# A change to a kernel

A Trainium2 kernel in Tile for eight cores. Each change is traced through the code before it is run; then its result is given, and at the end why.

## The reference

~~~python
import math
import jax, jax.numpy as jnp
from jax import lax
import numpy as np
D_MODEL = 2048
BATCH = 1
SEQ = 256
DEPTH = 1
GRID_W = 64
CTX_LEN = 256
CONV_WIDTH = D_MODEL // 2
CONV_TAPS = 3
N_DIFF_HEADS = 8
DIFF_HEAD_DIM = 64
ATTN_WIDTH = N_DIFF_HEADS * 2 * DIFF_HEAD_DIM
ROPE_THETA = 10000.0
AXIS_ROT = DIFF_HEAD_DIM // 2
Q_BLOCK = 128
RMS_EPS = 1e-6
QK_SCALE = DIFF_HEAD_DIM ** -0.5
A_OFF = 0
Q_OFF = A_OFF + 4 * CONV_WIDTH
K_OFF = Q_OFF + ATTN_WIDTH
V_OFF = K_OFF + ATTN_WIDTH
ZB_OFF = V_OFF + ATTN_WIDTH
G_OFF = ZB_OFF + ATTN_WIDTH
PROJ_COLS = G_OFF + 2 * D_MODEL
kernel_name = "hybrid_shortconv_diffattn_dit_block"
def _rms(x):
    xf = x.astype(jnp.float32)
    return (xf * lax.rsqrt(jnp.mean(xf * xf, axis=-1, keepdims=True) + RMS_EPS)).astype(x.dtype)
def _axial_rope_tables(n_tokens, dtype):
    rows = n_tokens // GRID_W
    row = jnp.repeat(jnp.arange(rows, dtype=jnp.float32), GRID_W)
    col = jnp.tile(jnp.arange(GRID_W, dtype=jnp.float32), rows)
    inv_freq = ROPE_THETA ** (-jnp.arange(0, AXIS_ROT, 2, dtype=jnp.float32) / AXIS_ROT)
    ang_r = row[:, None] * inv_freq
    ang_c = col[:, None] * inv_freq
    ang = jnp.concatenate([ang_r, ang_r, ang_c, ang_c], axis=-1)
    return jnp.cos(ang).astype(dtype), jnp.sin(ang).astype(dtype)
def _rotate_half(y):
    y1, y2 = jnp.split(y, 2, axis=-1)
    return jnp.concatenate([-y2, y1], axis=-1)
def _apply_axial_rope(t, cos, sin):
    tr, tc = jnp.split(t, 2, axis=-1)
    rot = jnp.concatenate([_rotate_half(tr), _rotate_half(tc)], axis=-1)
    return t * cos[:, None, None, :] + rot * sin[:, None, None, :]
def _heads_qk(t):
    return t.reshape(t.shape[0], t.shape[1], N_DIFF_HEADS, 2, DIFF_HEAD_DIM)
def _heads_v(t):
    return t.reshape(t.shape[0], t.shape[1], N_DIFF_HEADS, 2 * DIFF_HEAD_DIM)
def _diff_softmax_mix(q, k, v, lam):
    s = jnp.einsum("bqhcd,bkhcd->bchqk", q, k).astype(jnp.float32)
    p = jax.nn.softmax(s, axis=-1)
    a = p[:, 0] - lam * p[:, 1]
    return jnp.einsum("bhqk,bkhe->bqhe", a.astype(v.dtype), v)
def _latent_diff_attention(q, k_lat, v_lat, k_ctx, v_ctx, lam):
    b, s = q.shape[0], q.shape[1]
    k = jnp.concatenate([k_lat, k_ctx], axis=1)
    v = jnp.concatenate([v_lat, v_ctx], axis=1)
    n_blk = s // Q_BLOCK
    q_blocks = q.reshape(b, n_blk, Q_BLOCK, N_DIFF_HEADS, 2, DIFF_HEAD_DIM).transpose(1, 0, 2, 3, 4, 5)
    out = lax.map(lambda qb: _diff_softmax_mix(qb, k, v, lam), q_blocks)
    return out.transpose(1, 0, 2, 3, 4).reshape(b, s, N_DIFF_HEADS, 2 * DIFF_HEAD_DIM)
def _short_conv_branch(p_a, conv_w, w_out_a):
    xa, gb, gc, za = jnp.split(p_a, 4, axis=-1)
    u = gc * xa
    up = jnp.pad(u, ((0, 0), (1, 1), (0, 0)))
    y = conv_w[0] * up[:, :-2] + conv_w[1] * up[:, 1:-1] + conv_w[2] * up[:, 2:]
    return (gb * y * jax.nn.silu(za)) @ w_out_a
def _diff_attn_out(o, zb, subln_w, lam_init, w_out_b):
    o = _rms(o) * subln_w * (1.0 - lam_init)
    o = o.reshape(o.shape[0], o.shape[1], ATTN_WIDTH)
    return (o * jax.nn.silu(zb)) @ w_out_b
def _merge(y_a, y_b, p_g, w_o):
    g_a, g_b = jnp.split(jax.nn.sigmoid(p_g), 2, axis=-1)
    return (g_a * y_a + g_b * y_b) @ w_o
def setup_float32(seed: int = 0) -> dict:
    key = jax.random.key(0)
    ks = jax.random.split(key, 14)
    f32 = jnp.float32
    x = jax.random.normal(ks[0], (BATCH, SEQ, D_MODEL), f32)
    c = jax.random.normal(ks[1], (BATCH, D_MODEL), f32)
    ctx = jax.random.normal(ks[2], (BATCH, CTX_LEN, D_MODEL), f32)
    c_ctx = jax.random.normal(ks[3], (D_MODEL,), f32)
    w_ada = jax.random.normal(ks[4], (DEPTH, D_MODEL, 3 * D_MODEL), f32) * (0.5 * D_MODEL ** -0.5)
    b_ada = jax.random.normal(ks[5], (DEPTH, 3 * D_MODEL), f32) * 0.01
    w_in = jax.random.normal(ks[6], (DEPTH, D_MODEL, PROJ_COLS), f32) * (D_MODEL ** -0.5)
    conv_w = jax.random.normal(ks[7], (DEPTH, CONV_TAPS, CONV_WIDTH), f32) * (CONV_TAPS ** -0.5)
    diff_lambda = jax.random.normal(ks[8], (DEPTH, 4, DIFF_HEAD_DIM), f32) * 0.1
    subln_w = 1.0 + 0.01 * jax.random.normal(ks[9], (DEPTH, 2 * DIFF_HEAD_DIM), f32)
    w_out_a = jax.random.normal(ks[10], (DEPTH, CONV_WIDTH, D_MODEL), f32) * (CONV_WIDTH ** -0.5)
    w_out_b = jax.random.normal(ks[11], (DEPTH, ATTN_WIDTH, D_MODEL), f32) * (ATTN_WIDTH ** -0.5)
    w_o = jax.random.normal(ks[12], (DEPTH, D_MODEL, D_MODEL), f32) * (D_MODEL ** -0.5)
    final_norm_w = 1.0 + 0.01 * jax.random.normal(ks[13], (D_MODEL,), f32)
    return {"x": x, "c": c, "ctx": ctx, "c_ctx": c_ctx, "w_ada": w_ada, "b_ada": b_ada,
            "w_in": w_in, "conv_w": conv_w, "diff_lambda": diff_lambda, "subln_w": subln_w,
            "w_out_a": w_out_a, "w_out_b": w_out_b, "w_o": w_o, "final_norm_w": final_norm_w}
def reference_float32(x, c, ctx, c_ctx, w_ada, b_ada, w_in, conv_w, diff_lambda, subln_w,
              w_out_a, w_out_b, w_o, final_norm_w):
    cos, sin = _axial_rope_tables(x.shape[1], x.dtype)
    for l in range(DEPTH):
        lam_init = 0.8 - 0.6 * math.exp(-0.3 * l)
        dl = diff_lambda[l].astype(jnp.float32)
        lam = jnp.exp(jnp.sum(dl[0] * dl[1])) - jnp.exp(jnp.sum(dl[2] * dl[3])) + lam_init
        shift, scale, gate = jnp.split(jax.nn.silu(c) @ w_ada[l] + b_ada[l], 3, axis=-1)
        c_shift, c_scale, c_gate = jnp.split(jax.nn.silu(c_ctx) @ w_ada[l] + b_ada[l], 3, axis=-1)
        h = _rms(x) * (1.0 + scale[:, None]) + shift[:, None]
        hc = _rms(ctx) * (1.0 + c_scale) + c_shift
        if l + 1 < DEPTH:
            pc = hc @ w_in[l]
            q_c = _heads_qk(pc[..., Q_OFF:K_OFF]) * QK_SCALE
            k_c = _heads_qk(pc[..., K_OFF:V_OFF])
            v_c = _heads_v(pc[..., V_OFF:ZB_OFF])
            o_c = _diff_softmax_mix(q_c, k_c, v_c, lam)
            y_ac = _short_conv_branch(pc[..., A_OFF:Q_OFF], conv_w[l], w_out_a[l])
            y_bc = _diff_attn_out(o_c, pc[..., ZB_OFF:G_OFF], subln_w[l], lam_init, w_out_b[l])
            ctx_next = ctx + c_gate * _merge(y_ac, y_bc, pc[..., G_OFF:], w_o[l])
        else:
            pkv = hc @ w_in[l][:, K_OFF:ZB_OFF]
            k_c = _heads_qk(pkv[..., :ATTN_WIDTH])
            v_c = _heads_v(pkv[..., ATTN_WIDTH:])
            ctx_next = ctx
        p = h @ w_in[l]
        q = _apply_axial_rope(_heads_qk(p[..., Q_OFF:K_OFF]), cos, sin) * QK_SCALE
        k = _apply_axial_rope(_heads_qk(p[..., K_OFF:V_OFF]), cos, sin)
        v = _heads_v(p[..., V_OFF:ZB_OFF])
        o = _latent_diff_attention(q, k, v, k_c, v_c, lam)
        y_a = _short_conv_branch(p[..., A_OFF:Q_OFF], conv_w[l], w_out_a[l])
        y_b = _diff_attn_out(o, p[..., ZB_OFF:G_OFF], subln_w[l], lam_init, w_out_b[l])
        x = x + gate[:, None] * _merge(y_a, y_b, p[..., G_OFF:], w_o[l])
        ctx = ctx_next
    return _rms(x) * final_norm_w
_drawn_inputs = setup_float32
def setup_float32(seed=0):
    import zlib
    import numpy as np
    out = dict(_drawn_inputs(seed))
    spreads = {}
    factors = {'b_ada': 7.352, 'diff_lambda': 8.0, 'subln_w': 8.0, 'final_norm_w': 5.563}
    for name, (base, spread) in spreads.items():
        noise = np.random.default_rng([zlib.crc32(name.encode()), seed]).standard_normal(out[name].shape)
        drawn = base * np.exp(spread * noise) if base else spread * noise
        out[name] = __import__('jax').numpy.asarray(drawn.astype(out[name].dtype))
    for name, factor in factors.items():
        out[name] = (out[name] * factor).astype(out[name].dtype)
    return out
def setup_inputs():
    return {k: jnp.asarray(v).astype(jnp.bfloat16) for k, v in setup_float32(0).items()}
def reference(**inputs):
    out = reference_float32(**{k: v.astype(jnp.float32) for k, v in inputs.items()})
    return jax.tree.map(lambda v: v.astype(jnp.bfloat16), out)
~~~

## The kernel

This version passes the check below. Lines that stand in the diff are not repeated here, as marked.

~~~python
import math
# ... lines 2 to 7 stand in the diff
T = 256
CW = 1024
Q_OFF = 4096
K_OFF = 5120
V_OFF = 6144
ZB_OFF = 7168
G_OFF = 8192
# ... lines 15 to 20 stand in the diff
    rows = T // 64
    row = np.repeat(np.arange(rows, dtype=np.float32), 64)
    col = np.tile(np.arange(64, dtype=np.float32), rows)
    inv = (10000.0 ** (-np.arange(0, 32, 2, dtype=np.float32) / 32)).astype(np.float32)
    ar, ac = row[:, None] * inv, col[:, None] * inv
    ang = np.concatenate([ar, ar, ac, ac], axis=-1)
    cos, sin = np.cos(ang).T, np.sin(ang).T
    cos = np.concatenate([cos, cos], 0)
    sin = np.concatenate([sin, sin], 0)
    rot = np.zeros((P, P), np.float32)
    for m in range(P):
        base, j = m // 32 * 32, m % 32
        if j < 16:
# ... lines 34 to 51 stand in the diff
        tc.psum_pool(name="pss", bufs=1) as pss,
# ... lines 53 to 126 stand in the diff
        ub_e = tl("ub_e", [P, 8, T])
        m_m = [tl(f"m_m{i}", [P, T]) for i in range(2)]
        m_e = [tl(f"m_e{i}", [P, 8, T]) for i in range(2)]
        z_m = [tl(f"z_m{i}", [P, 256]) for i in range(2)]
# ... lines 131 to 282 stand in the diff
                o1 = tl(f"o1{qt}", [P, 128], f32)
# ... lines 284 to 347 stand in the diff
~~~

## The check

Each version is built for the chip and then run in the instruction-level simulator with its race detector on. The run must end, and the outputs must be finite and agree with the reference within bounds. A version can fail by a data race, a semaphore race, a deadlock, NaN or inf, wrong values, a read of memory that it has not written, or a refusal by the build. The simulator fills memory that was never written with NaN and refuses most reads of bytes that still belong to an earlier tile. Tile gives a tile its slot at its first write; tiles of one tag take their slots in the order in which the code first writes them, while other ready work may be reordered; a deadlock over slots is found when the kernel is built.

## Change 1, to the kernel above

~~~diff
--- before.py
+++ after.py
@@ -2,6 +2,8 @@
 import numpy as np
 import concourse.bass as bass
 from concourse import mybir
+from concourse.kernels.custom_comms.operand import DstId, remote_transfer
+from concourse.libnrt import PhysicalAddress, get_dma_mask_from_physical, logical_to_physical_core_id
 P = 128
 D = 2048
 KT = 16
@@ -15,6 +17,8 @@
 EPS = 1e-6
 LAM_INIT = 0.8 - 0.6 * math.exp(0.0)
 QK = 64 ** -0.5
+LAG = 4
+WARM0, WARM1, WARM2 = 6, 6, 6
 def input_shard_spec():
     return {}
 def _tables():
@@ -34,18 +38,33 @@
             rot[base + j + 16, m] = -1.0
         else:
             rot[base + j - 16, m] = 1.0
-    return np.concatenate([cos, sin, rot, np.eye(P, dtype=np.float32)], 1).astype(mybir.dt.np(mybir.dt.bfloat16))
+    cos, sin, ones = cos, sin, np.ones((P, P), np.float32)
+    return np.concatenate([cos, sin, rot, np.eye(P, dtype=np.float32), ones], 1).astype(mybir.dt.np(mybir.dt.bfloat16))
+def _block_sum():
+    k = np.arange(P)
+    return (k[:, None] % 32 == k[None, :] % 32).astype(np.float32)
+def _peers(arm):
+    node = arm.node_id_4 & 1
+    base = arm.logical - arm.logical % 8
+    return [logical_to_physical_core_id(base + r, node) for r in range(8)], arm.logical % 8
+def _engines(src, dst, n, taken=0):
+    free = get_dma_mask_from_physical(src, dst) & ~taken
+    mine = [e for e in range(15, -1, -1) if free >> e & 1][:n]
+    assert len(mine) == n
+    return sum(1 << e for e in mine)
 def kernel(tc, ins, outs):
     nc = tc.nc
-    bf, f32 = mybir.dt.bfloat16, mybir.dt.float32
+    bf, f32, i32 = mybir.dt.bfloat16, mybir.dt.float32, mybir.dt.int32
     A = mybir.AluOpType
     F = mybir.ActivationFunctionType
+    E = mybir.EngineType
     X = mybir.AxisListType.X
     out = outs[0]
     w_in, w_ada, w_o = ins["w_in"][0], ins["w_ada"][0], ins["w_o"][0]
     w_oa, w_ob = ins["w_out_a"][0], ins["w_out_b"][0]
-    V, S, G, SY = nc.vector, nc.scalar, nc.gpsimd, nc.sync
+    V, S, G, SY, TE = nc.vector, nc.scalar, nc.gpsimd, nc.sync, nc.tensor
     table = nc.inline_tensor(_tables(), name="rope_tab")
+    table32 = nc.inline_tensor(_block_sum(), name="blk_tab")
     with (
         tc.sbuf_pool(name="sb", bufs=1) as sb,
         tc.psum_pool(name="pmm", bufs=4) as pmm,
@@ -53,74 +72,96 @@
         tc.psum_pool(name="ptr", bufs=2) as ptr,
     ):
         pid = SY.partition_id()
+        pid_s = S.partition_id()
         def tl(name, shape, dt=bf, tag=None):
             return sb.tile(shape, dt, name=name, tag=tag or name)
         def mm_tile():
             return pmm.tile([P, 512], f32, name="mm")
-        i32 = mybir.dt.int32
-        def rsqrt(t):
-            shape = list(t.shape)
-            y = sb.tile(shape, f32, name="rsq_y", bufs=2)
-            a = sb.tile(shape, f32, name="rsq_a", bufs=2)
-            V.tensor_scalar(y[:].bitcast(i32), t[:].bitcast(i32), 1, None, A.logical_shift_right)
-            V.tensor_scalar(y[:].bitcast(i32), y[:].bitcast(i32), -1.0, float(0x5F3759DF), A.mult, A.add)
-            for it in range(3):
-                V.tensor_tensor(a[:], y[:], y[:], A.mult)
-                V.tensor_tensor(a[:], a[:], t[:], A.mult)
-                V.tensor_scalar(a[:], a[:], -0.5, 1.5, A.mult, A.add)
-                V.tensor_tensor(t[:] if it == 2 else y[:], y[:], a[:], A.mult)
+        def tr_tile():
+            return ptr.tile([P, 1024], bf, name="tr")
+        def rsqrt16(m, name):
+            a = tl(name + "_a", [P, 1], f32)
+            y = tl(name + "_y", [P, 1], f32)
+            V.tensor_scalar(y[:].bitcast(i32), m.bitcast(i32), -0.5, float(0x5F3759DF), A.mult, A.add)
+            V.scalar_tensor_tensor(a[:], y[:], m, y[:], A.mult, A.mult)
+            V.tensor_scalar(y[:], a[:], -3.0, y[:], A.add, A.mult)
+            V.scalar_tensor_tensor(a[:], y[:], m, y[:], A.mult, A.mult)
+            V.tensor_scalar(y[:], a[:], -12.0, y[:], A.add, A.mult)
+            return y
+        bulk = []
+        def load(dst, src):
+            ins_ = SY.dma_start(out=dst, in_=src)
+            if len(bulk) >= LAG:
+                tc.add_manual_dep(ins_.ins, bulk[-LAG].ins.name,
+                                  mybir.DependencyInfo(mybir.DependencyClass.Sync, mybir.DependencyReason.DATA),
+                                  reason="bounded DMA queue")
+            bulk.append(ins_)
+            return ins_
+        xs = tl("xs", [P, 512])
+        cs = tl("cs", [P, 512])
         cin = tl("cin", [P, 2, KT])
         S.dma_start(out=cin[:, 0], in_=ins["c"][0].rearrange("(p k) -> p k", p=P))
         S.dma_start(out=cin[:, 1], in_=ins["c_ctx"][:].rearrange("(p k) -> p k", p=P))
-        tab = tl("tab", [P, 768])
+        for c in range(4):
+            SY.dma_start(out=xs[32 * c:32 * c + 32], in_=ins["x"][0, bass.ds(pid * 32, 32), c * 512:(c + 1) * 512])
+        tab = tl("tab", [P, 896])
+        blk = tl("blk", [P, P], f32)
         S.dma_start(out=tab[:], in_=table[:, :])
-        cosT, sinT, rot, ident = tab[:, 0:256], tab[:, 256:512], tab[:, 512:640], tab[:, 640:768]
+        S.dma_start(out=blk[:], in_=table32[:, :])
+        cosT, sinT, rot, ident, onesq = tab[:, 0:256], tab[:, 256:512], tab[:, 512:640], tab[:, 640:768], tab[:, 768:896]
+        ones = onesq[0:1, :]
         row = tl("row", [1, 256 + 128 + 256 + 768])
         dl_r, sub_r, fw_r, b_r = row[:, 0:256], row[:, 256:384], row[:, 384:640], row[:, 640:1408]
+        S.dma_start(out=b_r.rearrange("o (s c) -> o s c", s=3),
+                    in_=ins["b_ada"][:].rearrange("o (s c) -> o s c", s=3)[:, :, bass.ds(pid_s * 256, 256)])
+        for c in range(4):
+            S.dma_start(out=cs[32 * c:32 * c + 32], in_=ins["ctx"][0, bass.ds(pid_s * 32, 32), c * 512:(c + 1) * 512])
         S.dma_start(out=dl_r, in_=ins["diff_lambda"].rearrange("l a b -> l (a b)"))
         S.dma_start(out=sub_r, in_=ins["subln_w"][:, :])
-        xs = tl("xs", [64, D], tag="b2")
-        SY.dma_start(out=xs[0:32], in_=ins["x"][0, bass.ds(pid * 32, 32), :])
-        SY.dma_start(out=xs[32:64], in_=ins["ctx"][0, bass.ds(pid * 32, 32), :])
-        wada = tl("wada", [P, KT, 768])
+        S.dma_start(out=fw_r, in_=ins["final_norm_w"][:].unsqueeze(0)[:, bass.ds(pid_s * 256, 256)])
+        cw = tl("cw", [3, P])
+        S.dma_start(out=cw[:], in_=ins["conv_w"][0][:, bass.ds(pid_s * 128, 128)])
+        wada = tl("wada", [P, 3, KT, 256])
         wav = w_ada.rearrange("(p k) c -> p k c", p=P)
-        for s, off in ((0, 2048), (1, 0)):
-            for h in range(2):
-                SY.dma_start(out=wada[:, 8 * h:8 * h + 8, s * 256:(s + 1) * 256],
-                             in_=wav[:, 8 * h:8 * h + 8, bass.ds(pid * 256 + off, 256)])
-        for s, off in ((0, 2048), (1, 0), (2, 4096)):
-            SY.dma_start(out=b_r[:, s * 256:(s + 1) * 256], in_=ins["b_ada"][:, bass.ds(pid * 256 + off, 256)])
-        SY.dma_start(out=fw_r, in_=ins["final_norm_w"][:].unsqueeze(0)[:, bass.ds(pid * 256, 256)])
-        cw = tl("cw", [3, P])
-        SY.dma_start(out=cw[:], in_=ins["conv_w"][0][:, bass.ds(pid * 128, 128)])
+        def load_ada(s):
+            off = (2048, 0, 4096)[s]
+            for q in range(4):
+                load(wada[:, s, 4 * q:4 * q + 4], wav[:, 4 * q:4 * q + 4, bass.ds(pid * 256 + off, 256)])
+        load_ada(0)
+        load_ada(1)
         wiv = w_in.rearrange("(k p) c -> p k c", p=P)
-        names = ["q", "k", "v", "gc", "xa", "za", "gb", "zb"]
-        offs = dict(q=Q_OFF, k=K_OFF, v=V_OFF, zb=ZB_OFF, xa=0, gb=1024, gc=2048, za=3072)
-        wsec = {}
-        for n in names:
-            wsec[n] = tl("w_" + n, [P, KT, 128])
-            for h in range(2):
-                SY.dma_start(out=wsec[n][:, 8 * h:8 * h + 8], in_=wiv[:, 8 * h:8 * h + 8, bass.ds(pid * 128 + offs[n], 128)])
+        par, pair = pid & 1, pid >> 1
+        sec_off = [(Q_OFF, ZB_OFF), (K_OFF, V_OFF), (0, 1024), (2048, 3072)]
+        wsec = []
+        for i, (e, o) in enumerate(sec_off):
+            w = tl(f"w_s{i}", [P, KT, 256])
+            for q in range(4):
+                load(w[:, 4 * q:4 * q + 4], wiv[:, 4 * q:4 * q + 4, bass.ds(pair * 256 + par * (o - e) + e, 256)])
+            wsec.append(w)
         wg = tl("wg", [P, 2, KT, 256])
         for s in range(2):
-            for h in range(4):
-                SY.dma_start(out=wg[:, s, 4 * h:4 * h + 4], in_=wiv[:, 4 * h:4 * h + 4, bass.ds(pid * 256 + G_OFF + s * D, 256)])
+            for q in range(4):
+                load(wg[:, s, 4 * q:4 * q + 4], wiv[:, 4 * q:4 * q + 4, bass.ds(pid * 256 + G_OFF + s * D, 256)])
+        load_ada(2)
+        wo = tl("wo", [P, KT, 256])
+        for q in range(4):
+            load(wo[:, 4 * q:4 * q + 4], w_o.rearrange("(k p) c -> p k c", p=P)[:, 4 * q:4 * q + 4, bass.ds(pid * 256, 256)])
         wout = tl("wout", [P, 2, 8, 256])
         for s, w in ((0, w_oa), (1, w_ob)):
-            SY.dma_start(out=wout[:, s], in_=w.rearrange("(k p) c -> p k c", p=P)[:, :, bass.ds(pid * 256, 256)])
-        for h in range(2):
-            SY.dma_start(out=wada[:, 8 * h:8 * h + 8, 512:768], in_=wav[:, 8 * h:8 * h + 8, bass.ds(pid * 256 + 4096, 256)])
-        wo = tl("wo", [P, KT, 256])
-        for h in range(2):
-            SY.dma_start(out=wo[:, 8 * h:8 * h + 8], in_=w_o.rearrange("(k p) c -> p k c", p=P)[:, 8 * h:8 * h + 8, bass.ds(pid * 256, 256)])
+            for q in range(2):
+                load(wout[:, s, 4 * q:4 * q + 4], w.rearrange("(k p) c -> p k c", p=P)[:, 4 * q:4 * q + 4, bass.ds(pid * 256, 256)])
         xres = tl("xres", [P, 2, 256])
-        SY.dma_start(out=xres[:], in_=ins["x"][0].rearrange("(t p) c -> p t c", p=P)[:, :, bass.ds(pid * 256, 256)])
+        load(xres[:], ins["x"][0].rearrange("(t p) c -> p t c", p=P)[:, :, bass.ds(pid * 256, 256)])
         mod_m = tl("mod_m", [P, 8], f32)
         mod_e = tl("mod_e", [P, 8, 8], f32)
-        xn_m = tl("xn_m", [P, KT, 32])
-        xn_e = tl("xn_e", [P, 8, KT * 32])
+        xn_m = [tl(f"xn_m{i}", [P, 8, 32]) for i in range(2)]
+        xn_e = [tl(f"xn_e{i}", [P, 8, 256]) for i in range(2)]
         cn_m = tl("cn_m", [P, KT, 32])
         cn_e = tl("cn_e", [P, 8, KT * 32])
+        e1 = tl("e1", [P, 2, 768])
+        e2 = tl("e2", [P, 2, 512])
+        d1 = tl("d1", [P, 2, 768])
+        d2 = tl("d2", [P, 2, 512])
         ua_m = tl("ua_m", [P, T])
         ua_e = tl("ua_e", [P, 8, T])
         ub_m = tl("ub_m", [P, T])
@@ -131,152 +172,193 @@
         z_e = [tl(f"z_e{i}", [P, 8, 256]) for i in range(2)]
         s_m = [tl(f"s_m{i}", [P, 1], f32) for i in range(2)]
         s_e = [tl(f"s_e{i}", [P, 8, 1], f32) for i in range(2)]
-        shared = [*s_e, mod_e, xn_e, cn_e, ua_e, ub_e, *m_e, *z_e]
-        ones = tl("ones", [1, 128])
-        V.memset(ones[:], 1.0)
-        with tc.collective(replica_groups=[list(range(8))], shared_outs=[t[:] for t in shared], sems=11) as cc:
+        shared = [mod_e, *xn_e, cn_e, d1, d2, ua_e, ub_e, *m_e, *z_e, *s_e]
+        for t in z_e:
+            G.memset(t[:], 0.0)
+        with (
+            tc.collective(replica_groups=[list(range(8))], shared_outs=[t[:] for t in shared], sems=14) as cc,
+            tc.manual_schedule(engines={E.PE}),
+        ):
             sems = iter(cc.sems)
             def gather(dst, src):
                 s = next(sems)
                 inc = cc.remote_dma_broadcast_einops(dst, src, remote_sem=s, repeat="R p f -> S p R f")
                 cc.wait_inc(s, inc, acquire=[dst])
-            sq = tl("sq", [64, D], tag="b0")
-            ss = tl("ss", [64, 2], f32)
-            S.activation(sq[:, 0:1024], xs[:, 0:1024], F.Square, accum_out=ss[:, 0:1])
-            V.scalar_tensor_tensor(sq[:, 1024:], xs[:, 1024:], 1.0, xs[:, 1024:], A.mult, A.mult, accum_out=ss[:, 1:2])
-            rs = tl("rs", [64, 1], f32)
-            V.tensor_tensor(rs[:], ss[:, 0:1], ss[:, 1:2], A.add)
-            V.tensor_scalar(rs[:], rs[:], 1.0 / D, EPS, A.mult, A.add)
-            rsqrt(rs)
-            xn = tl("xn", [64, D], tag="b1")
-            V.tensor_scalar(xn[:], xs[:], rs[:], None, A.mult)
-            for h in range(2):
-                pt = ptr.tile([P, 1024], bf, name="tr")
-                for i in range(8):
-                    ko = h * 8 + i
-                    nc.tensor.transpose(pt[:, i * 64:(i + 1) * 64], xn[:, ko * 128:(ko + 1) * 128], ident[0:64, 0:64])
-                pv = pt[:, 0:512].rearrange("p (k t) -> p k t", t=64)
-                V.tensor_copy(xn_m[:, 8 * h:8 * h + 8, :], pv[:, :, 0:32])
-                S.copy(cn_m[:, 8 * h:8 * h + 8, :], pv[:, :, 32:64])
-            gather(xn_e[:], xn_m[:].rearrange("p k t -> p (k t)"))
-            gather(cn_e[:], cn_m[:].rearrange("p k t -> p (k t)"))
+            def pair_swap(dst, src):
+                s = next(sems)
+                for arm in tc.SwitchCoreId([E.Pool], n=256):
+                    phys, me = _peers(arm)
+                    taken, transfers = 0, []
+                    for t in range(2):
+                        to = phys[me - me % 2 + t]
+                        mask = _engines(arm.pa.phys, to, 8, taken)
+                        taken |= mask
+                        pa = PhysicalAddress.from_phys(to)
+                        transfers.append(remote_transfer(dst_ids=[DstId(rid=arm.pa.rid, pnc=pa.pnc)], dma_engine_mask=mask,
+                                                         remote_sem=s.sem, src=src[:, t], dst=dst[:, me % 2]))
+                    cc.remote_dma_fused(transfers)
+                cc.wait_inc(s, 16, acquire=[dst[:]])
+            def to_rank0(dst, src):
+                s = next(sems)
+                for arm in tc.SwitchCoreId([E.Pool], n=256):
+                    phys, me = _peers(arm)
+                    mask = _engines(arm.pa.phys, phys[0], 8)
+                    cc.remote_dma(dst[:, me], src[:], remote_sem=s, pid=PhysicalAddress.from_phys(phys[0]).pnc,
+                                  routing_id=arm.pa.rid, dma_engine_mask=mask)
+                    if me == 0:
+                        cc.wait_inc(s, 64, acquire=[dst[:]])
+            def own_rows(src, name, outs_):
+                sq = tl(name + "_sq", [P, 512])
+                ss = tl(name + "_ss", [P, 2], f32)
+                S.activation(sq[:], src[:], F.Square, accum_out=ss[:, 0:1])
+                p = mm_tile()
+                TE.matmul(p[:, 0:1], blk[:], ss[:, 0:1], start=True, stop=True)
+                V.tensor_scalar(ss[:, 1:2], p[:, 0:1], 1.0 / D, EPS, A.mult, A.add)
+                y = rsqrt16(ss[:, 1:2], name)
+                n = tl(name + "_n", [P, 512])
+                V.tensor_scalar(n[:], src[:], y[:], 1.0 / 16, A.mult, A.mult)
+                pt = tr_tile()
+                for j in range(4):
+                    TE.transpose(pt[:, j * 128:(j + 1) * 128], n[:, j * 128:(j + 1) * 128], ident)
+                pv = pt[:, 0:512].rearrange("p (j c t) -> p c j t", j=4, c=4)
+                return pv
             th = tl("th_c", [P, 2, KT], f32)
             S.activation(th[:], cin[:], F.Tanh, scale=0.5)
             sc_f = tl("sc_f", [P, 2, KT], f32)
             V.scalar_tensor_tensor(sc_f[:], th[:], 1.0, cin[:], A.add, A.mult)
             sc = tl("sc", [P, KT, 2])
             V.tensor_scalar(sc[:].rearrange("p k c -> p c k"), sc_f[:], 0.5, None, A.mult)
+            def warm(n):
+                p = mm_tile()
+                for i in range(n):
+                    TE.matmul(p[:, 0:256], ident, tab[:, 0:256], start=True, stop=True)
+            warm(WARM0)
+            pv = own_rows(xs, "xo", None)
+            for i in range(2):
+                V.tensor_copy(xn_m[i][:].rearrange("p (c j) t -> p c j t", c=2), pv[:, 2 * i:2 * i + 2])
+                gather(xn_e[i][:], xn_m[i][:].rearrange("p k t -> p (k t)"))
+            warm(WARM1)
             pa = mm_tile()
-            for s in range(2):
+            def ada_cols(p, s, cols):
                 for t in range(2):
-                    o = pa[:, (s * 2 + t) * 2:(s * 2 + t) * 2 + 2]
-                    nc.tensor.matmul(o, b_r[:, s * 256 + t * 128:s * 256 + t * 128 + 128], ones[:, 0:2], start=True, stop=False)
+                    o = p[:, (s * 2 + t) * 2:(s * 2 + t) * 2 + 2]
+                    TE.matmul(o, b_r[:, (1 - s) * 256 + t * 128:(1 - s) * 256 + t * 128 + 128], ones[:, 0:2], start=True, stop=False)
                     for k in range(KT):
-                        nc.tensor.matmul(o, wada[:, k, s * 256 + t * 128:s * 256 + t * 128 + 128], sc[:, k, :], start=False, stop=(k == KT - 1))
+                        TE.matmul(o, wada[:, s, k, t * 128:t * 128 + 128], sc[:, k, :], start=False, stop=(k == KT - 1))
+            ada_cols(pa, 0, None)
             V.tensor_scalar(mod_m[:, 0:4], pa[:, 0:4], 1.0, None, A.add)
+            warm(WARM2)
+            cv = own_rows(cs, "co", None)
+            S.copy(cn_m[:].rearrange("p (c j) t -> p c j t", c=4), cv)
+            ada_cols(pa, 1, None)
             V.tensor_copy(mod_m[:, 4:8], pa[:, 4:8])
             gather(mod_e[:], mod_m[:])
+            gather(cn_e[:], cn_m[:].rearrange("p k t -> p (k t)"))
             h = [tl(f"h{k}", [P, 512]) for k in range(KT)]
-            for w, src in ((0, xn_e), (1, cn_e)):
-                for k in range(KT):
-                    r, t = k // 2, k % 2
-                    V.tensor_scalar(h[k][:, w * 256:(w + 1) * 256].rearrange("p (r t) -> p r t", r=8),
-                                    src[:, :, k * 32:(k + 1) * 32],
-                                    mod_e[:, r, t * 2 + w:t * 2 + w + 1], mod_e[:, r, 4 + t * 2 + w:4 + t * 2 + w + 1],
-                                    A.mult, A.add)
+            def modulate(k, w, src):
+                r, t = k // 2, k % 2
+                V.tensor_scalar(h[k][:, w * 256:(w + 1) * 256].rearrange("p (r t) -> p r t", r=8), src,
+                                mod_e[:, r, t * 2 + w:t * 2 + w + 1], mod_e[:, r, 4 + t * 2 + w:4 + t * 2 + w + 1],
+                                A.mult, A.add)
+            for k in range(KT):
+                modulate(k, 0, xn_e[k // 8][:, :, k % 8 * 32:(k % 8 + 1) * 32])
+            for k in range(KT):
+                modulate(k, 1, cn_e[:, :, k * 32:(k + 1) * 32])
             pc = mm_tile()
-            nc.tensor.matmul(pc[:, 0:3], cw[:], ident[0:3, 0:3], start=True, stop=True)
-            nc.tensor.matmul(pc[:, 4:5], sub_r, ones[:, 0:1], start=True, stop=True)
+            TE.matmul(pc[:, 0:3], cw[:], ident[0:3, 0:3], start=True, stop=True)
+            TE.matmul(pc[:, 4:5], sub_r, ones[:, 0:1], start=True, stop=True)
             cst = tl("cst", [P, 8], f32)
             V.tensor_copy(cst[:, 0:3], pc[:, 0:3])
             V.tensor_scalar(cst[:, 4:5], pc[:, 4:5], 0.5 * (1.0 - LAM_INIT), None, A.mult)
             pl = mm_tile()
-            nc.tensor.matmul(pl[:, 0:256], ones[:], dl_r, start=True, stop=True)
+            TE.matmul(pl[:, 0:256], ones, dl_r, start=True, stop=True)
+            TE.matmul(pl[:, 256:512], ones, fw_r, start=True, stop=True)
             dl = tl("dl", [P, 256], f32)
-            V.tensor_copy(dl[:], pl[:, 0:256])
+            S.copy(dl[:], pl[:, 0:256])
+            fw = tl("fw", [P, 256], f32)
+            S.copy(fw[:], pl[:, 256:512])
             dls = tl("dls", [P, 4], f32)
             dlj = tl("dlj", [P, 64], f32)
             V.scalar_tensor_tensor(dlj[:], dl[:, 0:64], 1.0, dl[:, 64:128], A.mult, A.mult, accum_out=dls[:, 0:1])
             V.scalar_tensor_tensor(dlj[:], dl[:, 128:192], 1.0, dl[:, 192:256], A.mult, A.mult, accum_out=dls[:, 1:2])
             S.activation(dls[:, 2:4], dls[:, 0:2], F.Exp)
             lam = tl("lam", [P, 1], f32)
-            V.tensor_tensor(lam[:], dls[:, 2:3], dls[:, 3:4], A.subtract)
-            V.tensor_scalar(lam[:], lam[:], LAM_INIT, None, A.add)
-            pf = mm_tile()
-            nc.tensor.matmul(pf[:, 0:256], ones[:], fw_r, start=True, stop=True)
-            fw = tl("fw", [P, 256], f32)
-            S.copy(fw[:], pf[:, 0:256])
-            def project(n, width):
+            V.tensor_scalar(lam[:], dls[:, 2:3], dls[:, 3:4], LAM_INIT, A.subtract, A.add)
+            def project(i, t, width):
                 p = mm_tile()
                 for k in range(KT):
-                    nc.tensor.matmul(p[:, 0:width], wsec[n][:, k], h[k][:, 0:width], start=(k == 0), stop=(k == KT - 1))
+                    TE.matmul(p[:, 0:width], wsec[i][:, k, t * 128:(t + 1) * 128], h[k][:, 0:width], start=(k == 0), stop=(k == KT - 1))
                 return p
+            for t in range(2):
+                p = project(0, t, 256)
+                S.copy(e1[:, t, 0:256], p[:, 0:256])
+            for t in range(2):
+                p = project(1, t, 512)
+                S.copy(e1[:, t, 256:768], p[:])
+            pair_swap(d1, e1)
+            for t in range(2):
+                p = project(2, t, 256)
+                S.copy(e2[:, t, 0:256], p[:, 0:256])
+            q_r, k_r, zb, vT = d1[:, 0, 0:256], d1[:, 0, 256:768], d1[:, 1, 0:256], d1[:, 1, 256:768]
             qk = {}
-            for n, width in (("q", 256), ("k", 512)):
-                p = project(n, width)
-                raw = tl(n + "_raw", [P, 512])
-                S.copy(raw[:, 0:width], p[:, 0:width])
+            for n, src in (("q", q_r), ("k", k_r)):
                 pr = mm_tile()
-                nc.tensor.matmul(pr[:, 0:256], rot, raw[:, 0:256], start=True, stop=True)
-                t1 = tl(n + "_t1", [P, 256], f32)
-                t2 = tl(n + "_t2", [P, 256], f32)
-                V.tensor_tensor(t1[:], raw[:, 0:256], cosT, A.mult)
+                TE.matmul(pr[:, 0:256], rot, src[:, 0:256], start=True, stop=True)
+                t1 = tl(n + "_t1", [P, 256])
+                t2 = tl(n + "_t2", [P, 256])
+                o = tl(n + "_o", [P, 256])
+                V.tensor_tensor(t1[:], src[:, 0:256], cosT, A.mult)
                 V.tensor_tensor(t2[:], pr[:, 0:256], sinT, A.mult)
-                V.tensor_tensor(raw[:, 0:256], t1[:], t2[:], A.add)
-                qk[n] = raw
-            p = project("v", 512)
-            vT = tl("vT", [P, 512])
-            S.copy(vT[:], p[:])
-            pt = ptr.tile([P, 1024], bf, name="tr")
+                V.tensor_tensor(o[:], t1[:], t2[:], A.add)
+                qk[n] = o
+            pt = tr_tile()
             for i in range(4):
-                nc.tensor.transpose(pt[:, i * 128:(i + 1) * 128], vT[:, i * 128:(i + 1) * 128], ident)
+                TE.transpose(pt[:, i * 128:(i + 1) * 128], vT[:, i * 128:(i + 1) * 128], ident)
             vv = tl("vv", [P, 4, 128])
-            V.tensor_copy(vv[:].rearrange("p a b -> p (a b)"), pt[:, 0:512])
-            p = project("gc", 256)
-            gc_s = tl("gc_s", [P, 256])
-            S.copy(gc_s[:], p[:, 0:256])
-            p = project("xa", 256)
-            u = tl("u", [P, 258])
-            V.memset(u[:, 0:1], 0.0)
-            V.memset(u[:, 257:258], 0.0)
-            V.tensor_tensor(u[:, 1:257], p[:, 0:256], gc_s[:], A.mult)
-            cy = tl("cy", [P, 256], f32)
-            V.tensor_scalar(cy[:], u[:, 0:256], cst[:, 0:1], None, A.mult)
-            V.scalar_tensor_tensor(cy[:], u[:, 1:257], cst[:, 1:2], cy[:], A.mult, A.add)
-            V.scalar_tensor_tensor(cy[:], u[:, 2:258], cst[:, 2:3], cy[:], A.mult, A.add)
-            p = project("za", 256)
-            tza = tl("tza", [P, 256])
-            sza = tl("sza", [P, 256], f32)
-            S.activation(tza[:], p[:, 0:256], F.Tanh, scale=0.5)
-            V.scalar_tensor_tensor(sza[:], tza[:], 1.0, p[:, 0:256], A.add, A.mult)
-            V.tensor_tensor(cy[:], cy[:], sza[:], A.mult)
-            p = project("gb", 256)
-            V.scalar_tensor_tensor(ua_m[:], p[:, 0:256], 0.5, cy[:], A.mult, A.mult)
-            gather(ua_e[:], ua_m[:])
-            p = project("zb", 256)
+            S.copy(vv[:].rearrange("p a b -> p (a b)"), pt[:, 0:512])
             tzb = tl("tzb", [P, 256])
-            szb = tl("szb", [P, 256], f32)
-            S.activation(tzb[:], p[:, 0:256], F.Tanh, scale=0.5)
-            V.scalar_tensor_tensor(szb[:], tzb[:], 1.0, p[:, 0:256], A.add, A.mult)
-            for qt in range(2):
+            szb = tl("szb", [P, 256])
+            S.activation(tzb[:], zb, F.Tanh, scale=0.5)
+            V.scalar_tensor_tensor(szb[:], tzb[:], 1.0, zb, A.add, A.mult)
+            for t in range(2):
+                p = project(3, t, 256)
+                S.copy(e2[:, t, 256:512], p[:, 0:256])
+            pair_swap(d2, e2)
+            def gate_proj(s, ct):
+                p = mm_tile()
+                for k in range(KT):
+                    TE.matmul(p[:, 0:256], wg[:, s, k, ct * 128:(ct + 1) * 128], h[k][:, 0:256], start=(k == 0), stop=(k == KT - 1))
+                g = tl(f"tg{s}{ct}", [P, 256])
+                S.activation(g[:], p[:, 0:256], F.Tanh, scale=0.5)
+                return g
+            def scores(qt):
                 st = pss.tile([P, 2, 512], f32, name="st")
                 for c in range(2):
-                    nc.tensor.matmul(st[:, c], qk["q"][c * 64:(c + 1) * 64, qt * 128:(qt + 1) * 128], qk["k"][c * 64:(c + 1) * 64, :], start=True, stop=True)
+                    lo, hi = c * 64, (c + 1) * 64
+                    qs = qk["q"][lo:hi, qt * 128:(qt + 1) * 128]
+                    TE.matmul(st[:, c, 0:256], qs, qk["k"][lo:hi, :], start=True, stop=True)
+                    TE.matmul(st[:, c, 256:512], qs, k_r[lo:hi, 256:512], start=True, stop=True)
                 nm = tl(f"nm{qt}", [P, 2], f32)
                 V.tensor_reduce(nm[:], st[:], X, A.max, negate=True)
                 V.tensor_scalar(nm[:], nm[:], QK, None, A.mult)
                 pr_ = tl(f"pr{qt}", [P, 2, 512])
                 sm = tl(f"sm{qt}", [P, 2], f32)
-                po = mm_tile()
                 for c in range(2):
                     S.activation(pr_[:, c], st[:, c], F.Exp, bias=nm[:, c:c + 1], scale=QK, accum_out=sm[:, c:c + 1])
-                    pt = ptr.tile([P, 1024], bf, name="tr")
+                return pr_, sm
+            def mix(qt, pr_, sm):
+                po = mm_tile()
+                pTs = []
+                for c in range(2):
+                    pt = tr_tile()
                     for i in range(4):
-                        nc.tensor.transpose(pt[:, i * 128:(i + 1) * 128], pr_[:, c, i * 128:(i + 1) * 128], ident)
+                        TE.transpose(pt[:, i * 128:(i + 1) * 128], pr_[:, c, i * 128:(i + 1) * 128], ident)
                     pT = tl(f"pT{qt}{c}", [P, 512])
                     V.tensor_copy(pT[:], pt[:, 0:512])
+                    pTs.append(pT)
+                for c in range(2):
                     for i in range(4):
-                        nc.tensor.matmul(po[:, c * 128:(c + 1) * 128], pT[:, i * 128:(i + 1) * 128], vv[:, i], start=(i == 0), stop=(i == 3))
+                        TE.matmul(po[:, c * 128:(c + 1) * 128], pTs[c][:, i * 128:(i + 1) * 128], vv[:, i], start=(i == 0), stop=(i == 3))
                 rc = tl(f"rc{qt}", [P, 2], f32)
                 V.reciprocal(rc[:], sm[:])
                 V.tensor_tensor(rc[:, 1:2], rc[:, 1:2], lam[:], A.mult)
@@ -284,64 +366,103 @@
                 V.tensor_scalar(o1[:], po[:, 128:256], rc[:, 1:2], None, A.mult)
                 o0 = tl(f"o0{qt}", [P, 128], f32)
                 V.scalar_tensor_tensor(o0[:], po[:, 0:128], rc[:, 0:1], o1[:], A.mult, A.subtract)
-                so = tl(f"so{qt}", [P, 1], f32)
-                V.scalar_tensor_tensor(o1[:], o0[:], 1.0, o0[:], A.mult, A.mult, accum_out=so[:])
-                V.tensor_scalar(so[:], so[:], 1.0 / 128, EPS, A.mult, A.add)
-                rsqrt(so)
+                so = tl(f"so{qt}", [P, 2], f32)
+                V.scalar_tensor_tensor(o1[:], o0[:], 1.0, o0[:], A.mult, A.mult, accum_out=so[:, 0:1])
+                V.tensor_scalar(so[:, 1:2], so[:, 0:1], 1.0 / 128, EPS, A.mult, A.add)
+                y = rsqrt16(so[:, 1:2], f"so{qt}")
                 on = tl(f"on{qt}", [P, 128])
-                V.tensor_scalar(on[:], o0[:], so[:], None, A.mult)
-                pt = ptr.tile([P, 1024], bf, name="tr")
-                nc.tensor.transpose(pt[:, 0:128], on[:], ident)
+                V.tensor_scalar(on[:], o0[:], y[:], 1.0 / 16, A.mult, A.mult)
+                return on
+            def ub(qt, on):
+                pt = tr_tile()
+                TE.transpose(pt[:, 0:128], on[:], ident)
                 V.scalar_tensor_tensor(ub_m[:, qt * 128:(qt + 1) * 128], pt[:, 0:128], cst[:, 4:5], szb[:, qt * 128:(qt + 1) * 128], A.mult, A.mult)
+            tg = {}
+            a0 = scores(0)
+            tg[0, 0] = gate_proj(0, 0)
+            a1 = scores(1)
+            on0 = mix(0, *a0)
+            tg[1, 0] = gate_proj(1, 0)
+            on1 = mix(1, *a1)
+            xa, gc, gb, za = d2[:, 0, 0:256], d2[:, 0, 256:512], d2[:, 1, 0:256], d2[:, 1, 256:512]
+            u = tl("u", [P, 258])
+            V.memset(u[:, 0:1], 0.0)
+            V.memset(u[:, 257:258], 0.0)
+            V.tensor_tensor(u[:, 1:257], xa, gc, A.mult)
+            cy = tl("cy", [P, 256], f32)
+            V.tensor_scalar(cy[:], u[:, 0:256], cst[:, 0:1], None, A.mult)
+            V.scalar_tensor_tensor(cy[:], u[:, 1:257], cst[:, 1:2], cy[:], A.mult, A.add)
+            V.scalar_tensor_tensor(cy[:], u[:, 2:258], cst[:, 2:3], cy[:], A.mult, A.add)
+            tza = tl("tza", [P, 256])
+            sza = tl("sza", [P, 256])
+            S.activation(tza[:], za, F.Tanh, scale=0.5)
+            V.scalar_tensor_tensor(sza[:], tza[:], 1.0, za, A.add, A.mult)
+            V.scalar_tensor_tensor(sza[:], sza[:], 0.5, gb, A.mult, A.mult)
+            V.tensor_tensor(ua_m[:], cy[:], sza[:], A.mult)
+            gather(ua_e[:], ua_m[:])
+            tg[0, 1] = gate_proj(0, 1)
+            ub(0, on0)
+            ub(1, on1)
             gather(ub_e[:], ub_m[:])
-            tg = {}
+            tg[1, 1] = gate_proj(1, 1)
+            pgc = mm_tile()
+            for t in range(2):
+                TE.matmul(pgc[:, t:t + 1], b_r[:, 512 + t * 128:640 + t * 128], ones[:, 0:1], start=True, stop=False)
+                for k in range(KT):
+                    TE.matmul(pgc[:, t:t + 1], wada[:, 2, k, t * 128:t * 128 + 128], sc[:, k, 0:1], start=False, stop=(k == KT - 1))
+            gcol = tl("gcol", [P, 2], f32)
+            V.tensor_scalar(gcol[:], pgc[:, 0:2], 0.5, None, A.mult)
+            pgb = mm_tile()
+            for t in range(2):
+                hi = tl(f"g_hi{t}", [P, P])
+                lo = tl(f"g_lo{t}", [P, P])
+                V.tensor_scalar(hi[:], ident, gcol[:, t:t + 1], None, A.mult)
+                V.scalar_tensor_tensor(lo[:], ident, gcol[:, t:t + 1], hi[:], A.mult, A.subtract)
+                TE.matmul(pgb[:, t * 128:(t + 1) * 128], onesq, hi[:], start=True, stop=False)
+                TE.matmul(pgb[:, t * 128:(t + 1) * 128], onesq, lo[:], start=False, stop=True)
+            gate = tl("gate", [P, 256])
+            V.tensor_copy(gate[:], pgb[:, 0:256])
+            for q in range(4):
+                V.tensor_tensor(wo[:, 4 * q:4 * q + 4], wo[:, 4 * q:4 * q + 4],
+                                gate[:].unsqueeze(1).broadcast_to([P, 4, 256]), A.mult)
+            def out_proj(s, ct, e):
+                p = mm_tile()
+                for k in range(8):
+                    TE.matmul(p[:, 0:256], wout[:, s, k, ct * 128:(ct + 1) * 128], e[:, k], start=(k == 0), stop=(k == 7))
+                return p
+            ma = []
             for ct in range(2):
-                for s in range(2):
-                    p = mm_tile()
-                    for k in range(KT):
-                        nc.tensor.matmul(p[:, 0:256], wg[:, s, k, ct * 128:(ct + 1) * 128], h[k][:, 0:256], start=(k == 0), stop=(k == KT - 1))
-                    g = tl(f"tg{s}{ct}", [P, 256])
-                    S.activation(g[:], p[:, 0:256], F.Tanh, scale=0.5)
-                    tg[s, ct] = g
-            scb = tl("scb", [P, KT, 128], tag="b2")
-            V.tensor_copy(scb[:], sc[:, :, 0:1].broadcast_to([P, KT, 128]))
-            pg = mm_tile()
-            nc.tensor.matmul(pg[:, 0:256], ones[:], b_r[:, 512:768], start=True, stop=False)
-            for k in range(KT):
-                nc.tensor.matmul(pg[:, 0:256], scb[:, k], wada[:, k, 512:768], start=False, stop=(k == KT - 1))
-            gate = tl("gate", [P, 256], f32)
-            V.tensor_scalar(gate[:], pg[:, 0:256], 0.5, None, A.mult)
+                ya = out_proj(0, ct, ua_e)
+                m = tl(f"ma{ct}", [P, 256], f32)
+                V.scalar_tensor_tensor(m[:], tg[0, ct][:], 1.0, ya[:, 0:256], A.add, A.mult)
+                ma.append(m)
             for ct in range(2):
-                ya, yb = mm_tile(), mm_tile()
-                for s, (pp, e) in enumerate(((ya, ua_e), (yb, ub_e))):
-                    for k in range(8):
-                        nc.tensor.matmul(pp[:, 0:256], wout[:, s, k, ct * 128:(ct + 1) * 128], e[:, k], start=(k == 0), stop=(k == 7))
-                ma = tl(f"ma{ct}", [P, 256], f32)
+                yb = out_proj(1, ct, ub_e)
                 mb = tl(f"mb{ct}", [P, 256], f32)
-                V.scalar_tensor_tensor(ma[:], tg[0, ct][:], 1.0, ya[:, 0:256], A.add, A.mult)
                 V.scalar_tensor_tensor(mb[:], tg[1, ct][:], 1.0, yb[:, 0:256], A.add, A.mult)
-                V.tensor_tensor(m_m[ct][:], ma[:], mb[:], A.add)
+                V.tensor_tensor(m_m[ct][:], ma[ct][:], mb[:], A.add)
                 gather(m_e[ct][:], m_m[ct][:])
             zp = [mm_tile(), mm_tile()]
+            for tt in range(2):
+                TE.matmul(zp[tt][:, 0:256], ident, xres[:, tt], start=True, stop=False)
             for ct in range(2):
                 for tt in range(2):
                     for r in range(8):
-                        nc.tensor.matmul(zp[tt][:, 0:256], m_e[ct][:, r, tt * 128:(tt + 1) * 128], wo[:, 2 * r + ct],
-                                         start=(ct == 0 and r == 0), stop=(ct == 1 and r == 7))
+                        TE.matmul(zp[tt][:, 0:256], m_e[ct][:, r, tt * 128:(tt + 1) * 128], wo[:, 2 * r + ct],
+                                  start=False, stop=(ct == 1 and r == 7))
             for tt in range(2):
-                z = tl(f"z{tt}", [P, 256], f32)
-                V.tensor_tensor(z[:], zp[tt][:, 0:256], gate[:], A.mult)
-                V.tensor_tensor(z[:], z[:], xres[:, tt], A.add)
                 zj = tl(f"zj{tt}", [P, 256], f32)
-                S.activation(zj[:], z[:], F.Square, accum_out=s_m[tt][:])
+                S.activation(zj[:], zp[tt][:, 0:256], F.Square, accum_out=s_m[tt][:])
+                V.tensor_tensor(z_m[tt][:], zp[tt][:, 0:256], fw[:], A.mult)
                 gather(s_e[tt][:], s_m[tt][:])
-                V.tensor_tensor(z_m[tt][:, 0:256], z[:], fw[:], A.mult)
-                gather(z_e[tt][:], z_m[tt][:])
+                to_rank0(z_e[tt], z_m[tt])
             for tt in range(2):
-                zs = tl(f"zs{tt}", [P, 1], f32)
-                V.tensor_reduce(zs[:], s_e[tt][:].rearrange("p r o -> p (r o)"), X, A.add)
-                V.tensor_scalar(zs[:], zs[:], 1.0 / D, EPS, A.mult, A.add)
-                rsqrt(zs)
-                fo = tl(f"fo{tt}", [P, 8, 256], tag=f"b{tt}")
-                V.tensor_scalar(fo[:], z_e[tt][:, :, 0:256], zs[:], None, A.mult)
-                SY.dma_start(out=out[0, tt * 128:(tt + 1) * 128, :], in_=fo[:].rearrange("p r c -> p (r c)"))
+                zs = tl(f"zs{tt}", [P, 2], f32)
+                V.tensor_reduce(zs[:, 0:1], s_e[tt][:].rearrange("p r o -> p (r o)"), X, A.add)
+                V.tensor_scalar(zs[:, 1:2], zs[:, 0:1], 1.0 / D, EPS, A.mult, A.add)
+                y = rsqrt16(zs[:, 1:2], f"zs{tt}")
+                fo = tl(f"fo{tt}", [P, 8, 256], tag=f"w_s{tt}")
+                for hh in range(2):
+                    V.tensor_scalar(fo[:, 4 * hh:4 * hh + 4], z_e[tt][:, 4 * hh:4 * hh + 4], y[:], 1.0 / 16, A.mult, A.mult)
+                    SY.dma_start(out=out[0, tt * 128:(tt + 1) * 128, hh * 1024:(hh + 1) * 1024],
+                                 in_=fo[:, 4 * hh:4 * hh + 4].rearrange("p r c -> p (r c)"))
~~~

### Trace

1. Hunks, in order.
- Imports of `remote_transfer`, `DstId`; constants `LAG`, `WARM0..2`.
- `_tables` gains `ones` (896 columns); new `_block_sum`, `_peers`, `_engines`.
- `rsqrt16`, `load` with manual deps, `xs`/`cs` as [128,512], `tab`, `blk`, new `b_r` load, `wada` [P,3,16,256], `wsec` pairs, `xn_m`/`xn_e` lists, `e1,e2,d1,d2`.
- `shared`, `sems=14`, `memset` of `z_e`, PE manual schedule, `pair_swap`, `to_rank0`, `own_rows`, `warm`, `ada_cols` on `pa`, `modulate`, `project`, rope, `scores`, `mix`.
- `ub`, conv branch, gate folded into `wo`, `zp` seeded with `xres`, final `fo` tagged `w_s{tt}`.

2. Semaphores. Gathers: `xn_e` 2, `mod_e`, `cn_e`, `ua_e`, `ub_e`, `m_e` 2, `s_e` 2 = 10. Swaps 2, `to_rank0` 2. Total 14, equal to `sems=14`; each is used once. In `pair_swap` a core receives one transfer from itself and one from its partner, 8 engines each; if each engine posts 1, that is the 16 waited for. `to_rank0`: 8 senders × 8 = 64. The Trainium skill does not say how these remote helpers increment.

3. SBUF, KiB per partition. `wada` 24, `wsec` 32, `wg` 16, `wo` 8, `wout` 8 = 88. `xn_e` 8, `cn_e` 8, `e1,e2,d1,d2` 10, `ua_e,ub_e` 8, `m_e` 8, `z_e` 8, `h` 16 = 66. Remaining tiles about 42. Sum near 196 against about 208. `fo` (4 KiB) takes the 8 KiB `w_s0`/`w_s1` slots, whose last readers are `project(0)` and `project(1)`, long before.

4. `own_rows`. Partition 32c+t holds token t, columns c·512 onward. `blk` sums partitions equal mod 32, so each gets the full row sum. Transpose j puts column c·512+j·128+p at free index j·128+32c+t; k = 4c+j. `xn_m[i]` takes c = 2i, 2i+1, so local index `(c j)` gives k = 8i+kk, which `xn_e[k // 8][:, :, k % 8 * 32:...]` reads. Both matmul operands are fp32, transposes write bf16 into a bf16 tile. Layout agrees.

5. `rsqrt16`. y0 ≈ m^-1/2 from −0.5·bits + magic in fp32. y1 = (a−3)·y0 = −2y'. Then a = 4·m·y'², and (a−12)·(−2y') = 8y'(3−my'²) = 16y''. The callers multiply by `1.0 / 16`. Two Newton steps leave about 1e-5 relative error.

6. Bias index. `b_r` now holds shift, scale, gate at s = 0,1,2. `wada[:, 0]` is offset 2048 (scale) and `ada_cols` reads `b_r[(1 - s) * 256 ...]` = columns 256.. for s=0, scale bias. s=1 reads shift bias with offset 0. Consistent.

7. Written-bits in `pa`. Groups at columns 0:2, 2:4, 4:6, 6:8 run one after another; each `start=True` clears the bank's bits only after the earlier group ended, and data stays (the Trainium skill, PSUM — Partial Sum Buffer). `warm(WARM2)` and `own_rows(cs)` take other tiles while `pa` is live, and two live tiles do not share a bank. `pgc`, `pgb`, `po`, `st` follow the same sequential pattern.

8. PSUM slots under PE program order. Does a PE instruction wait for a slot freed only by a later PE instruction? `mm` has 4 slots. Live at most: `pa` + warm + `p` = 3; later `ya`, `yb`, `zp` are released by VectorE reads (for `zp` a ScalarE read too) that depend only on earlier matmuls. `tr` has 2 slots: in `mix` both `pt` are freed by `tensor_copy`; `pv` and `cv` by copies that need no later PE work. `st` has 1 slot: `scores(1)` waits for the `Exp` of `scores(0)`, already fed. No cycle appears. The `LAG` deps point only backward to loads without slot waits.

9. `pair_swap` data. Even core of pair j loads q columns j·256.. and k; odd loads zb and v. `src[:, t]` goes to core 2j+t at `dst[:, me % 2]`. Core 2j+t holds q,k of head 2j+t in `d1[:, 0]` and zb,v in `d1[:, 1]`, matching `q_r, k_r, zb, vT`. Section 2 is (xa, gb), section 3 (gc, za): `d2[:, 0]` = xa|gc, `d2[:, 1]` = gb|za, as unpacked. All of `e1` (0:256, 256:768) and `e2` is written before each swap.

10. Row tiles in `scores`. c=0 uses partitions 0:64 and writes `st[:, 0]`, c=1 uses 64:128 and writes `st[:, 1]`; each is 2 KiB, its own bank. The two matmuls in one bank share a row tile. Context keys come unrotated from `k_r[lo:hi, 256:512]`, correct.

11. Gate. `gcol` = 0.5·gate per column; `hi`+`lo` on the diagonal, summed by `onesq`, lay it out along the free axis and broadcast it across the partitions. `gate` is bf16 and `wo` is scaled in place in bf16, after its loads and before `zp` reads it. This adds two roundings of about 2^-9. `zp[tt]` is seeded by `ident`·`xres` with `start=True`, all later matmuls `start=False`, each in its own bank.

12. Reads of `zp`. `S.activation(zj, zp[tt])` and `V.tensor_tensor(z_m, zp[tt], fw)` read one bank from two engines, which collides unless ordered; Tile serializes same-bank pairs of two engines within a tensor.

13. `z_e`. `G.memset(t[:], 0.0)` is a new local write to a shared out. Can it race with the remote write on rank 0? A peer issues `to_rank0` only after `m_e` gathers that needed rank 0's `m_m` broadcast, issued inside the collective after the memset is traced, and `z_e` is listed in `shared_outs`. Whether the broadcast waits for the memset's completion lies in helper code left out. The causal chain is long but not proven by printed lines.

14. Final reads. On rank 0, `V.tensor_scalar(fo, z_e[tt]...)` on VectorE must follow `cc.wait_inc(s, 64, acquire=[dst[:]])`, which sits inside `if me == 0` within a switch over `[E.Pool]` only. The acquire names `z_e[tt]`, so a dependency from that block to the VectorE read is declared. How a wait inside one arm is lowered is not printed. Ranks 1–7 read the zeroed `z_e`, finite, and write zeros to `out`; `input_shard_spec` is empty and the check's choice of core is left out. If `out` is one buffer for all cores, this gives a race or wrong values; if rank 0's copy is compared, it is right.

15. `to_rank0` with `me == 0` sends to itself through `remote_dma`, and `_engines` asserts 8 free engines, 16 in total for disjoint masks in `pair_swap`. The masks come from `get_dma_mask_from_physical`, not printed. `n=256` arms with `pid & 1`, `pid >> 1` register arithmetic and about 45 dynamic slices on SP also rest on the builder.

16. Weighing. Steps 4–11 close on printed lines: indices, slots, written-bits and numerics agree. No fault certain on every schedule is found. Open places, in order of meeting: build acceptance of the switch arms (15), the `z_e` memset against remote writes (13), the arm-local wait and zero outputs (14). The riskiest new access is the read of `z_e[tt]` on rank 0, closed by `cc.wait_inc(s, 64, acquire=[dst[:]])`. The version is forecast to pass, with substantial doubt.

Verdict before the run: it passes the check (chance of passing: 52 in 100).

### Result

The version passed the check.

## Why change 1 passed

A near version gave wrong values:

~~~text
AssertionError: relative error 2.733079e-01 > 2e-2
assert 0.27330790815264905 < 0.02
~~~

From that version to this one:

~~~diff
--- before.py
+++ after.py
@@ -243,5 +243,5 @@
                 for t in range(2):
                     o = p[:, (s * 2 + t) * 2:(s * 2 + t) * 2 + 2]
-                    TE.matmul(o, b_r[:, s * 256 + t * 128:s * 256 + t * 128 + 128], ones[:, 0:2], start=True, stop=False)
+                    TE.matmul(o, b_r[:, (1 - s) * 256 + t * 128:(1 - s) * 256 + t * 128 + 128], ones[:, 0:2], start=True, stop=False)
                     for k in range(KT):
                         TE.matmul(o, wada[:, s, k, t * 128:t * 128 + 128], sc[:, k, :], start=False, stop=(k == KT - 1))
~~~

The change replaced three separate bias loads, which placed the offsets 2048, 0, 4096 at slots 0, 1, 2, with one DMA through `rearrange("o (s c) -> o s c", s=3)`. That leaves `b_r` in the order of `b_ada`, which the reference splits as `shift, scale, gate`: shift bias in columns 0:256, scale bias in 256:512, gate bias in 512:768. `load_ada` keeps the old order, `off = (2048, 0, 4096)[s]`, so `wada[:, 0]` holds scale weights and `wada[:, 1]` shift weights.

The deciding rule comes from the code: the bias seeded into each accumulation group must belong to the section whose weights are added onto it. `b_r[:, (1 - s) * 256 + t * 128:...]` keeps this: s=0 reads 256:512, s=1 reads 0:256.

The near version read `b_r[:, s * 256 + t * 128:...]`. That adds the shift bias to the scale and the scale bias to the shift, for latent and context tokens alike, through `mod_e` into every `h[k]`. Both slices are written and finite, so only values change: "relative error 2.733079e-01 > 2e-2". The factor 7.352 on `b_ada` (spread about 0.074) likely makes the swap this visible. The message names no line, but this is the only line that differs. A chip run: not run.

The trace in hindsight. Step 6 decided it: it paired offset 2048 with columns 256.. and offset 0 with columns 0..; the near run confirms that line. Two counts are low. In step 3 the remaining tiles come to about 48 KiB, not 42, so the sum is near 202, still under about 208. In step 15 the dynamic slices on SP number 49, not about 45. Neither count changes a conclusion.

Steps 2, 13, 14 and 15 rested on left-out lines. The result settles them for the simulator only: the build accepted the switch arms, no race on `z_e` was reported, and zeros from ranks 1–7 did not fail the comparison. For step 14, the tools' rule is that `cc.wait_inc` by default executes nothing, and a later read of an acquired buffer after the join waits for the largest count over the arms, here 64, with the other arms padded up to it.

To carry over. When several per-section loads are merged into one DMA that keeps the source's order, write down the new column order of the tile and check every slice of it against the order of the weights it is paired with.
